# A change to a kernel

A Trainium2 kernel in raw Bass. Each change is traced through the code before it is run; then its result is given, and at the end why.

## The inputs

From the reference program:

~~~python
D_MODEL = 1024
BATCH = 1
SEQ = 1024
DEPTH = 1
PLE_DIM = 256
D_RG = D_MODEL // 2
RG_BLOCKS = 8
RG_BLOCK = D_RG // RG_BLOCKS
CONV_WIDTH = 4
RG_C = 8.0
D_HG = D_MODEL // 2
HG_HEAD_DIM = 128
HG_HEADS = D_HG // HG_HEAD_DIM
HG_CHUNK = 64
D_MIX = D_RG + D_HG
D_IN = 2 * D_RG + 4 * D_HG
EPS = 1e-6
DEPTH_2 = 2
CHUNK = 64
Q_BLOCK = 128
N_A = DEPTH_2 // 2
N_B = DEPTH_2 - N_A
ALPHA = (2.0 * DEPTH_2) ** 0.25
BETA = (8.0 * DEPTH_2) ** -0.25
A_HEAD_DIM = 64
A_HEADS = D_MODEL // A_HEAD_DIM
LORA_W = 64
LORA_A = 64
LORA_G = 128
GN_EPS = 64e-5
B_HEAD_DIM = 64
B_HEADS = D_MODEL // (2 * B_HEAD_DIM)
SUBLN_EPS = 1e-5
REL_BUCKETS = 32
REL_MAX_DIST = 128
D_FF = 4 * D_MODEL
LN_EPS = 1e-5
_drawn_inputs = setup_inputs
def setup_inputs(seed=0):
    out = dict(first_inputs(seed))
    for name, value in second_inputs(seed + 1).items():
        if name != "x":
            out[name + "_2"] = value
    return out
def setup_inputs(seed=0):
    import zlib
    import numpy as np
    out = dict(_drawn_inputs(seed))
    spreads = {}
    factors = {'rg_ba': 8.0,
     'rg_bx': 7.06,
     'hg_lb': 8.0,
     'ple_norm_w': 3.186,
     'b_ple_gate': 3.121,
     'a_w1_2': 8.0,
     'a_w2_2': 8.0,
     'a_a0_2': 7.095,
     'a_k_k_2': 6.255,
     'a_k_a_2': 5.414,
     'a_lnx_g_2': 5.913,
     'a_lnx_b_2': 8.0,
     'b_subln_g_2': 5.21}
    for name, (base, spread) in spreads.items():
        noise = np.random.default_rng([zlib.crc32(name.encode()), seed]).standard_normal(out[name].shape)
        drawn = base * np.exp(spread * noise) if base else spread * noise
        out[name] = __import__('jax').numpy.asarray(drawn.astype(out[name].dtype))
    for name, factor in factors.items():
        out[name] = (out[name] * factor).astype(out[name].dtype)
    return out
~~~

## The kernel

This version passes the check below. Parts that the changes do not touch are left out, as marked.

~~~python
import math
from contextlib import ExitStack
import numpy as np
import concourse.bass as bass
from concourse import mybir
F32, F32R = mybir.dt.float32, mybir.dt.float32r
ALU = mybir.AluOpType
ACT = mybir.ActivationFunctionType
P = 128
T = 1024
D = 1024
KT = D // P
TT = T // P
# ... lines 14 to 24 left out
HEAD = 64
HEADS_A = D // HEAD
# ... lines 27 to 46 left out
class Sig:
    def __init__(self, k, name, step=1):
        self.sem, self.step, self.n, self.at = k.ctx.enter_context(k.nc.semaphore(name)), step, 0, {}
        self.k = k
        k.sigs.append(self)
    def mark(self, key):
        self.n += self.step
        assert self.k.counted or key not in self.at, key
        self.at[key] = self.n
        return self.sem, self.step
    def __call__(self, key):
        return self.sem, (self.at[key] if self.k.counted else self.at.get(key, 0))
class Slots:
# ... lines 60 to 67 left out
    def take(self, key, marks=1):
        i = self.n % len(self.views)
        self.n += 1
        self.slot[key], self.since[key] = i, self.total[i]
        self.total[i] += marks
        self.until[key] = self.total[i]
        return self.views[i]
    def free(self, key):
        return self.read[self.slot[key]].sem, self.since[key]
    def view(self, key):
        return self.views[self.slot[key]]
    def mark(self, key, i=0):
        return self.read[self.slot[key]].mark((key, i))
    def done(self, key):
        return self.read[self.slot[key]].sem, self.until[key]
# ... lines 83 to 86 left out
        self.do, self.past = do, {}
    def wait_ge(self, sem, value):
        if self.past.get(sem.name, 0) < value:
            self.past[sem.name] = value
            self.do.wait_ge(sem, value)
class Counting:
    def then_inc(self, sem, n):
        return self
    def wait_ge(self, sem, value):
        return self
    def matmul(self, *a, **k):
        return self
    def transpose(self, *a, **k):
        return self
    def activation(self, *a, **k):
        return self
# ... lines 103 to 106 left out
    def tensor_tensor(self, *a, **k):
        return self
    def tensor_scalar(self, *a, **k):
        return self
# ... lines 111 to 118 left out
    def reciprocal(self, *a, **k):
        return self
    def memset(self, *a, **k):
        return self
    def dma_start(self, *a, **k):
        return self
# ... lines 125 to 144 left out
    done = [0] * len(sides)
    for at in range(1, steps + 1):
        next(mains)
        for i, (side, n) in enumerate(sides):
# ... lines 149 to 189 left out
class Core:
# ... lines 191 to 201 left out
        self.stats = sb("stats", 96)
# ... lines 203 to 216 left out
        psum = ctx.enter_context(nc.psum_tensor("psum", [P, 4, T], F32))
        self.psum_words = psum[:, :, :].rearrange("p u t -> p (u t)")
        self.ident = self.cst("ident")
        self.mm = Sig(self, "matmuls")
# ... lines 221 to 240 left out
    def bank(self, i, n=1):
# ... lines 242 to 255 left out
        self.blocks, self.before, self.used_by = [], {}, {}
# ... lines 257 to 259 left out
    def add(self, blocks, before=()):
# ... lines 261 to 294 left out
class Product:
# ... lines 296 to 303 left out
    def done(self, n):
        return self.k.mm((self.name, self.h, n))
    def over(self):
        return self.done(self.n - 1)
    def view(self, n, h=None):
        unit = self.k.units.view(self.key(n))
        if self.h is not None:
            return unit[:, half(n % 2)]
        return unit if h is None else unit[:, half(h)]
    def mark(self, n, i=0):
        return self.k.units.mark(self.key(n), i if self.h is None else n % 2)
# ... lines 315 to 323 left out
    def tensor(self, pe, n):
# ... lines 325 to 333 left out
        for kk in range(self.kt):
            for part_ready in self.ready(kk) if n == 0 else ():
                pe.wait_ge(*part_ready)
            for first, part, x in ((kk == 0, low, self.xh), (False, high, self.xl), (False, high, self.xh)):
                for h in self.halves:
                    done = pe.do.matmul(out[:, half(h if self.h is None else n % 2)], part[:, kk, cols], x[:, kk, half(h)],
                                        start=first, stop=kk == self.kt - 1 and part is high and x is self.xh,
                                        skip_group_check=True)
        done.then_inc(*k.mm.mark((self.name, self.h, n)))
        w.used_by[b] = (self.name, self.h, n)
class Norm(Phase):
# ... lines 345 to 348 left out
        self.values = k.stats[:, h * TT // 2:(h + 1) * TT // 2]
# ... lines 350 to 355 left out
    def square(self, ac, i):
# ... lines 357 to 371 left out
    def square_sums(self, pe, out):
        k, name = self.k, self.name
        pe.wait_ge(*k.norm_on_vector((name, "sum", KT - 1)))
        for j in range(TT // 2):
            done = pe.do.matmul(out[:, j:j + 1], self.acc[:, j * P:(j + 1) * P], k.cst("ones", 1), start=True, stop=True,
                                skip_group_check=True)
# ... lines 378 to 392 left out
    def root(self, ac):
# ... lines 394 to 452 left out
class LayerNorm(Norm):
# ... lines 454 to 475 left out
    def vector(self, ve):
        k, name = self.k, self.name
        mean = k.tmp[:, self.hs]
# ... lines 479 to 482 left out
        ve.do.tensor_scalar(mean, out[:, half(0)], 1.0 / D, None, ALU.mult).then_inc(*k.norm_on_vector.mark((name, "mean")))
# ... lines 484 to 586 left out
class InHalf(Phase):
# ... lines 588 to 598 left out
    def scalar(self, ac):
        for n in range(KT):
            self.k.weights.cast(ac, self.product.block(n))
            which, j = divmod(n, JT)
            dst = (self.proj.xa, self.proj.ga)[which][:, j, half(self.h)]
            ac.wait_ge(*self.product.done(n))
            ac.do.activation(dst, self.product.view(n), (ACT.Copy, ACT.Silu)[which]).then_inc(*self.product.mark(n))
# ... lines 606 to 610 left out
class InRest(Phase):
# ... lines 612 to 618 left out
    def turn(self, pe, j):
# ... lines 620 to 622 left out
        pe.wait_ge(*k.units.free(("v_turned", j)))
        for t in range(TT):
            done = pe.do.transpose(out[:, t * P:(t + 1) * P], self.proj.g[:, j % 2, t * P:(t + 1) * P], k.ident)
        done.then_inc(*k.mm.mark(("v_turned", j)))
# ... lines 627 to 632 left out
    def scalar(self, ac):
        k, g = self.k, self.proj.g
        for n in range(self.steps):
# ... lines 636 to 641 left out
            elif which == 2:
                ac.wait_ge(*self.product.done(n))
                if j >= 2:
                    ac.wait_ge(*k.mm(("v_turned", j - 2)))
                ac.do.copy(g[:, j % 2, :], unit).then_inc(*self.product.mark(n))
            elif which == 3:
                ac.wait_ge(*self.product.done(n))
                ac.wait_ge(*k.mm(("v_turned", JT - 1)))
                ac.do.activation(g[:, j, :], unit, ACT.Silu).then_inc(*self.product.mark(n))
            yield
    def vector(self, ve):
# ... lines 653 to 660 left out
        for j in range(JT):
            ve.wait_ge(*k.mm(("v_turned", j)))
            ve.do.tensor_copy(self.proj.v_tok[:, :, j * P:(j + 1) * P], tiles(k.units.view(("v_turned", j)), P)).then_inc(
# ... lines 664 to 669 left out
class SmallVectors:
# ... lines 671 to 678 left out
    def vector(self, ve):
# ... lines 680 to 688 left out
        ve.do.reciprocal(den, den).then_inc(*v.mark("1/den"))
# ... lines 690 to 704 left out
        ve.do.scalar_tensor_tensor(out=y, in0=poly, scalar=2.0, in1=y, op0=ALU.mult, op1=ALU.add).then_inc(*v.mark("softplus"))
# ... lines 706 to 715 left out
        ve.do.reciprocal(top, top).then_inc(*v.mark("1/sum"))
# ... lines 717 to 721 left out
        ac.do.activation(self.z, self.z, ACT.Exp, scale=-1.0).then_inc(*self.on_scalar.mark("z"))
        ac.wait_ge(*self.on_vector("e1"))
        ac.do.activation(self.e, self.e, ACT.Exp).then_inc(*self.on_scalar.mark("e"))
class RgLru:
# ... lines 726 to 728 left out
        self.gate_r, self.gate_i, self.decay, self.mult, self.conv = (k.area(i * T, T) for i in range(8, 13))
# ... lines 730 to 738 left out
    def tensor(self, pe):
        k = self.k
        pe.wait_ge(*self.gates_in((1, 1)))
        for j in range(JT):
            for _ in range(3):
                yield
            for w in range(2):
                unit = k.wide.take(("rg", w, j))
                pe.wait_ge(*self.on_vector(("conv", 0, j)))
                pe.wait_ge(*k.wide.free(("rg", w, j)))
                for h in range(2):
                    done = pe.do.matmul(unit[:, half(h)], self.gates[:, w, j, :], self.conv[:, half(h)], start=True, stop=True,
                                        skip_group_check=True)
# ... lines 752 to 792 left out
    def scalar(self, ac):
        k = self.k
        ac.wait_ge(*self.small.ready())
        for j in range(JT):
# ... lines 797 to 800 left out
            for w, dst, bias in ((0, self.gate_r, "rg_ba"), (1, self.gate_i, "rg_bx")):
                ac.wait_ge(*k.mm(("rg", w, j)))
                ac.do.activation(dst, k.wide.view(("rg", w, j)), ACT.Sigmoid, bias=k.col(bias, j)).then_inc(
# ... lines 804 to 812 left out
            ac.do.activation(self.mult, self.mult, ACT.Sqrt).then_inc(*self.on_scalar.mark(("mult", j)))
# ... lines 814 to 817 left out
class Hgrn2:
# ... lines 819 to 822 left out
        self.values = k.stats[:, TT:2 * TT]
# ... lines 824 to 828 left out
    def tensor(self, pe):
        k, v, a = self.k, self.on_vector, self.on_scalar
        pair = lambda x, t: x[:, t * P:(t + 1) * P]
        for h in range(JT):
# ... lines 833 to 837 left out
            pe.wait_ge(*k.wide.free(("hg_kd", h)))
# ... lines 839 to 843 left out
            pe.wait_ge(*k.wide.free(("hg_scores", h)))
# ... lines 845 to 850 left out
            for s in range(2):
                pe.wait_ge(*k.wide.free((f"hg_add{s}", h)))
# ... lines 853 to 861 left out
            pe.wait_ge(*k.wide.free(("hg_o", h)))
            for t in range(TT):
                o = pair(out, t)
                pe.do.matmul(o, v_h[:, t, :], tiles(self.scores, P)[:, t, :], start=t % 4 == 0, stop=False, skip_group_check=True)
                for s in range(2):
                    done = pe.do.matmul(o[:, s * C:(s + 1) * C], self.states[:, 2 * t + s, :],
                                        q_h[:, t * P + s * C:t * P + (s + 1) * C], start=False, stop=s == 1,
                                        skip_group_check=True)
# ... lines 870 to 872 left out
            pe.wait_ge(*a(("square", h)))
            pe.wait_ge(*k.wide.free(("hg_rstd", h)))
            for j in range(TT):
                done = pe.do.matmul(out[:, j:j + 1], pair(self.key, j), k.cst("ones", 1), start=True, stop=True,
                                    skip_group_check=True)
            done.then_inc(*k.mm.mark(("hg_squares", h)))
            pe.wait_ge(*a(("root", h)))
            for j in range(TT):
                done = pe.do.matmul(pair(out, j), self.values[:, j:j + 1].broadcast_to([P, P]), k.ident, start=True, stop=True,
                                    skip_group_check=True)
# ... lines 883 to 885 left out
    def vector(self, ve):
        k, v, a, key, ke, eb, kd = self.k, self.on_vector, self.on_scalar, self.key, self.ke, self.eb, self.kd
        for h in range(JT):
# ... lines 889 to 933 left out
            ve.do.tensor_scalar(self.values, unit[:, 0:TT], 1.0 / P, EPS, ALU.mult, ALU.add).then_inc(*v.mark(("variance", h)))
            ve.wait_ge(*v(("variance", h)))
            ve.do.reciprocal(self.values, self.values).then_inc(*v.mark(("inverse", h)))
# ... lines 937 to 944 left out
    def scalar(self, ac):
        k, v, a, key, ke, eb, kd = self.k, self.on_vector, self.on_scalar, self.key, self.ke, self.eb, self.kd
        for h in range(JT):
# ... lines 948 to 971 left out
            ac.do.activation(key, k.wide.view(("hg_o", h)), ACT.Square).then_inc(*a.mark(("square", h)))
            ac.wait_ge(*v(("inverse", h)))
            ac.do.activation(self.values, self.values, ACT.Sqrt).then_inc(*a.mark(("root", h)))
# ... lines 975 to 1073 left out
class OutHalf(Phase):
# ... lines 1075 to 1097 left out
    def scalar(self, ac):
        for n in range(KT):
            self.k.weights.cast(ac, self.product.block(n))
            ac.wait_ge(*self.product.read(n))
            self.norm.square(ac, n)
# ... lines 1103 to 1152 left out
class Gate(Phase):
# ... lines 1154 to 1168 left out
    def scalar(self, ac):
        k, h = self.k, self.h
        for n in range(KT + 1):
# ... lines 1172 to 1178 left out
            if n:
                ac.wait_ge(*self.out.added((h, n - 1)))
                self.norm.square(ac, n - 1)
# ... lines 1182 to 1201 left out
class MixProj:
    NAMES = ("r", "k", "a", "w", "v", "g")
    MIX = {"r": 0, "w": 1, "k": 2, "v": 3, "a": 4, "g": 5}
    def __init__(self, k, out):
# ... lines 1206 to 1216 left out
        self.spilled, self.lora_in_ready = [Sig(k, f"spilled_{h}", 16) for h in ("a", "b")], Sig(k, "lora_in", 16)
        self.stored = [Sig(k, f"scratch{i}_stored", 16) for i in range(4)]
        self.on_scalar, self.on_vector = Sig(k, "mix_on_scalar"), Sig(k, "mix_on_vector")
# ... lines 1220 to 1225 left out
        before = [out.gate_product[h].over for h in range(2)]
        for m in ("r", "k", "v", "g"):
            for h in range(2):
# ... lines 1229 to 1232 left out
                else:
                    product = self.products[m, h] = Product(k, m, each(a["w_" + m]), parts.ready, h)
                before[h] = product.over
        for h in range(2):
            self.products["g", h] = Product(k, "g", each(a["g2"]), lambda kk, h=h: [k.low_v(("g_hidden", h))], h, src=self.g_hidden,
# ... lines 1238 to 1271 left out
    def own_part(self, ac, m, h, j, dst):
# ... lines 1273 to 1275 left out
        ac.do.activation(dst, k.x_t[:, j, half(h)], ACT.Copy, scale=self.rest[:, i * KT + j:i * KT + j + 1]).then_inc(
            *self.on_scalar.mark(("own", m, h, j)))
    def shifted_part(self, ve, m, h, j, dst):
        k, first, last = self.k, 1 - h, (h + 1) * HALF
        ve.wait_ge(*self.on_scalar(("own", m, h, j)))
        ve.do.scalar_tensor_tensor(out=dst[:, first:], in0=k.x_t[:, j, h * HALF + first - 1:last - 1],
                                   scalar=k.col("a_mu_2", self.MIX[m] * KT + j), in1=dst[:, first:], op0=ALU.mult,
                                   op1=ALU.add).then_inc(*self.on_vector.mark(("mixed", m, h, j)))
class Rest(Phase):
# ... lines 1285 to 1291 left out
    def sync(self, sp):
        mix, k = self.mix, self.mix.k
        sp.wait_ge(*mix.out.ple_product.over())
        for dst, src in ((mix.lora_in, "lora_in"), (mix.lora_out, "lora_out")):
            sp.do.dma_start(dst, k.a[src]).then_inc(*mix.lora_in_ready.mark(src))
# ... lines 1297 to 1361 left out
class MixHalf(Phase):
# ... lines 1363 to 1376 left out
    def evacuate(self, eng, n):
        dst, earlier = self.mix.staged((self.m, self.h, n))
# ... lines 1379 to 1381 left out
        return dst, self.product.view(n)
# ... lines 1383 to 1398 left out
class LowIn(Phase):
# ... lines 1400 to 1406 left out
    def tensor(self, pe):
# ... lines 1408 to 1410 left out
        pe.wait_ge(*k.units.free((m, "hidden")))
        for h in range(2):
            for kk in range(KT):
                pe.wait_ge(*mix.on_vector(("mixed", m, h, kk)))
                done = pe.do.matmul(unit[rows, half(h)], tiles(mix.lora_in, P)[:, kk, rows], mix.plain[:, kk, half(h)],
                                    start=kk == 0, stop=kk == KT - 1, skip_group_check=True)
# ... lines 1417 to 1427 left out
class LowOut(Phase):
# ... lines 1429 to 1431 left out
    def tensor(self, pe):
        k, m, rows, mix = self.k, self.m, self.rows, self.mix
        pe.wait_ge(*k.units.done((m, "hidden")))
        for n in range(KT):
            unit = k.units.take((m, n), 2)
            pe.wait_ge(*k.units.free((m, n)))
            for h in range(2):
                done = pe.do.matmul(unit[:, half(h)], mix.lora_out[rows, n * P:(n + 1) * P], mix.hidden[rows, half(h)], start=True,
                                    stop=True, skip_group_check=True)
            done.then_inc(*k.mm.mark((m, n)))
            yield
    def scalar(self, ac):
        k, m, mix = self.k, self.m, self.mix
        for n in range(KT):
            ac.wait_ge(*k.mm((m, n)))
            for h in range(2):
                dst, earlier = mix.staged((m, h, n))
                ac.wait_ge(*earlier)
                ac.do.activation(dst, k.units.view((m, n))[:, half(h)], ACT.Sigmoid, bias=k.col(f"a_{m}0_2", n)).then_inc(
                    *k.units.mark((m, n), h))
            yield
    def vector(self, ve):
        k, mix = self.k, self.mix
        for n in range(KT if self.m == "w" else 0):
            ve.wait_ge(*k.units.done((self.m, n)))
            for h in range(2):
                dst, _ = mix.staged((self.m, h, n))
                ve.do.tensor_scalar(dst, dst, -math.exp(-0.5), None, ALU.mult).then_inc(*mix.on_vector.mark(("w", h, n)))
# ... lines 1460 to 1493 left out
                                ALU.subtract).then_inc(*k.low_v.mark(("g_hidden", h)))
            yield
    def gpsimd(self, po):
        self.k.weights.lower(po, self.products[0].first)
        yield
class Recurrence(Phase):
    def __init__(self, k, proj):
        self.k, self.proj = k, proj
        self.y_t = k.x_t
        used = [0]
        def take(n):
            used[0] += n
            assert used[0] <= k.arena_words
            return k.area(used[0] - n, n)
        self.r_, self.k_, self.a_, self.w_, self.v_, self.g_ = (take(T) for _ in range(6))
        self.kk_, self.ec_, self.en_, self.t_ = (take(T) for _ in range(4))
        self.f1, self.f2 = take(T), take(T)
        self.ar = [take(2 * T) for _ in range(2)]
        self.bk = take(2 * T)
        self.m = [take(2 * T) for _ in range(3)]
        self.bt = [take(T) for _ in range(3)]
        self.vu = [take(T) for _ in range(3)]
        self.state = tiles(take(T), P)
        self.l_c = [take(HALF) for _ in range(2)]
        self.fg_c = [take(T) for _ in range(2)]
        self.a_c = [take(HALF) for _ in range(2)]
        self.q_c = [take(HALF) for _ in range(2)]
        self.inv, self.rhs, self.y_tok = take(T), take(T), take(T)
        self.dec = [k.small[:, i * 2 * KT:(i + 1) * 2 * KT] for i in range(2)]
        self.norms, self.mean, self.var = k.stats[:, 16:32], k.stats[:, 32:48], k.stats[:, 48:64]
        self.both = [slice(0, C), slice(C, P)]
        self.ru = k.bank(0, 2)
        self.side = Slots(k, "side", [k.bank(b) for b in (2, 3)])
        self.main = Slots(k, "main", [k.bank(b) for b in range(4, 8)])
        self.loaded, self.g_loaded = Sig(k, "wkv_in", 16), Sig(k, "wkv_g_in", 16)
        self.ew, self.ea = Sig(k, "wkv_prepared_v"), Sig(k, "wkv_prepared_s")
        self.masked, self.inv_v, self.inv_p = Sig(k, "wkv_masked"), Sig(k, "wkv_inverse_v"), Sig(k, "wkv_level")
        self.chain_v, self.chain_s = Sig(k, "wkv_state"), Sig(k, "wkv_chain_s")
        self.out_v, self.out_s = Sig(k, "wkv_out_v"), Sig(k, "wkv_out_s")
        self.zeroed = Sig(k, "wkv_zeroed")
    def chunk(self, t, c):
        return 2 * t + c
    def block(self, v, j, c):
        return v[:, (j * 2 + c) * P:(j * 2 + c + 1) * P]
    def hv(self, v, h):
        return v[:, half(h)]
    def fgv(self, c):
        return [tiles(self.hv(self.fg_c[c], i), C) for i in range(2)]
    def sync(self, sp):
        k, flat = self.k, lambda name, t: self.proj.scratch[name][t].rearrange("p j c -> p (j c)")
        for key in self.proj.order[-4:]:
            sp.wait_ge(*self.proj.stored[self.proj.place[key] % 4](key))
        sp.wait_ge(*self.proj.over())
        sp.wait_ge(*self.proj.lora_in_ready("lora_out"))
        def load(t):
            if t:
                for of in (self.ew(("bk_k", t - 1)), self.side.done(("bonus", t - 1, 1)), self.ew(("dec", t - 1)), self.ew(("ar_r", t - 1)),
                           k.mm(("v_turned", "wkv", t - 1, 1)), self.ea(("e2", t - 1))):
                    sp.wait_ge(*of)
            for name, dst in (("w", self.w_), ("k", self.k_), ("a", self.a_), ("r", self.r_), ("v", self.v_)):
                sp.do.dma_start(dst, flat(name, t)).then_inc(*self.loaded.mark((name, t)))
        def load_g(t):
            if t:
                sp.wait_ge(*self.out_v(("y", t - 1)))
            sp.do.dma_start(self.g_, flat("g", t)).then_inc(*self.g_loaded.mark(t))
        load(0)
        for t in range(TT):
            if t + 1 < TT:
                load(t + 1)
            if t:
                load_g(t - 1)
        load_g(TT - 1)
        yield
    def elementwise_pe(self, pe, t):
        k, heads = self.k, self.k.cst("head_ones")
        yield
        yield
        bank = self.side.take(("norms", t))
        pe.wait_ge(*self.ea(("square", t)))
        pe.wait_ge(*self.side.free(("norms", t)))
        for j in range(TT):
            done = pe.do.matmul(bank[:, 2 * j:2 * j + 2], self.t_[:, j * P:(j + 1) * P], heads[:, ::HEAD], start=True, stop=True,
                                skip_group_check=True)
        done.then_inc(*k.mm.mark(("norms", t)))
        yield
        yield
        for h in range(2):
            bank = self.side.take(("norms_back", t, h))
            pe.wait_ge(*self.ew(("norms", t)))
            pe.wait_ge(*self.side.free(("norms_back", t, h)))
            values = self.norms[:, h * KT:(h + 1) * KT]
            for j in range(4):
                for i in range(2):
                    done = pe.do.matmul(bank[i * HEAD:(i + 1) * HEAD, j * P:(j + 1) * P],
                                        values[:, 2 * j + i:2 * j + i + 1].broadcast_to([P, HEAD]), k.ident, start=True,
                                        stop=True, skip_group_check=True)
            done.then_inc(*k.mm.mark(("norms_back", t, h)))
        for _ in range(7):
            yield
        for h in range(2):
            bank = self.side.take(("bonus", t, h))
            pe.wait_ge(*self.ew(("rk", t)))
            pe.wait_ge(*self.side.free(("bonus", t, h)))
            pe.do.matmul(bank, heads, self.hv(self.t_, h), start=True, stop=True, skip_group_check=True).then_inc(
                *k.mm.mark(("bonus", t, h)))
        yield
    def elementwise_ve(self, ve, t):
        k, ew, ea = self.k, self.ew, self.ea
        pairs, chunks = lambda v: tiles(v, P), lambda v: tiles(v, C)
        spread_w = lambda name: spread(k.cols(name, KT), P)
        ar4, bk4 = (v.rearrange("p (j w s) -> p j w s", w=2, s=C) for v in (self.ar[t % 2], self.bk))
        r_, k_, a_, w_, v_, kk_, ec_, en_, t_ = (self.r_, self.k_, self.a_, self.w_, self.v_, self.kk_, self.ec_, self.en_, self.t_)
        yield
        ve.wait_ge(*self.loaded(("v", t)))
        ve.do.tensor_tensor_scan(ec_, k.reset, w_, 0.0, ALU.mult, ALU.add).then_inc(*ew.mark(("sum", t)))
        ve.do.tensor_tensor(pairs(kk_), pairs(k_), spread_w("a_k_k_2"), ALU.mult).then_inc(*ew.mark(("kk0", t)))
        yield
        ve.wait_ge(*ew(("sum", t)))
        ve.do.tensor_tensor(w_, ec_, w_, ALU.subtract).then_inc(*ew.mark(("before", t)))
        yield
        ve.wait_ge(*self.side.done(("norms", t)))
        ve.do.tensor_scalar(self.norms, self.norms, 1e-12, None, ALU.max).then_inc(*ew.mark(("norms_max", t)))
        ve.wait_ge(*ew(("norms_max", t)))
        ve.do.reciprocal(self.norms, self.norms).then_inc(*ew.mark(("norms", t)))
        yield
        for h in range(2):
            ve.wait_ge(*k.mm(("norms_back", t, h)))
            ve.do.tensor_tensor(self.hv(kk_, h), self.hv(kk_, h), self.side.view(("norms_back", t, h)), ALU.mult).then_inc(
                *self.side.mark(("norms_back", t, h)))
        yield
        ve.wait_ge(*self.side.done(("norms_back", t, 1)))
        ve.do.scalar_tensor_tensor(out=t_, in0=a_, scalar=1.0, in1=k_, op0=ALU.subtract, op1=ALU.mult).then_inc(*ew.mark(("k0", t)))
        ve.wait_ge(*ew(("k0", t)))
        ve.do.tensor_tensor(pairs(t_), pairs(t_), spread_w("a_k_a_2"), ALU.mult).then_inc(*ew.mark(("k1", t)))
        yield
        ve.wait_ge(*ew(("k1", t)))
        ve.do.tensor_tensor(k_, k_, t_, ALU.add).then_inc(*ew.mark(("k2", t)))
        if t >= 2:
            ve.wait_ge(*k.mm(("rhs", t - 2, 1)))
        ve.wait_ge(*ea(("e1", t)))
        ve.do.scalar_tensor_tensor(out=ar4[:, :, 0, :], in0=chunks(kk_), scalar=-1.0, in1=chunks(w_), op0=ALU.mult,
                                   op1=ALU.mult).then_inc(*ew.mark(("ar_a", t)))
        yield
        ve.wait_ge(*ea(("e2", t)))
        ve.do.tensor_tensor(ar4[:, :, 1, :], chunks(r_), chunks(ec_), ALU.mult).then_inc(*ew.mark(("ar_r", t)))
        if t >= 2:
            ve.wait_ge(*self.state_done(t - 2, 1))
        ve.do.tensor_copy(self.dec[t % 2], chunks(ec_)[:, :, C - 1]).then_inc(*ew.mark(("dec", t)))
        yield
        ve.wait_ge(*ew(("k2", t)))
        ve.do.tensor_tensor(t_, kk_, a_, ALU.mult).then_inc(*ew.mark(("b0", t)))
        ve.wait_ge(*ew(("b0", t)))
        ve.wait_ge(*ea(("e0", t)))
        if t:
            ve.wait_ge(*k.mm(("bt", t - 1, 1, 1)))
        ve.do.tensor_tensor(bk4[:, :, 0, :], chunks(t_), chunks(en_), ALU.mult).then_inc(*ew.mark(("bk_b", t)))
        yield
        ve.wait_ge(*ew(("k2", t)))
        ve.do.tensor_tensor(bk4[:, :, 1, :], chunks(k_), chunks(en_), ALU.mult).then_inc(*ew.mark(("bk_k", t)))
        ve.wait_ge(*ew(("bk_b", t)))
        ve.do.tensor_tensor(t_, r_, k_, ALU.mult).then_inc(*ew.mark(("rk0", t)))
        yield
        ve.wait_ge(*ew(("rk0", t)))
        ve.do.tensor_tensor(pairs(t_), pairs(t_), spread_w("a_r_k_2"), ALU.mult).then_inc(*ew.mark(("rk", t)))
        yield
        for spilled in self.proj.spilled:
            ve.wait_ge(*spilled("x"))
        y_here = self.y_t[:, :, t * P:(t + 1) * P]
        for h in range(2):
            ve.wait_ge(*k.mm(("bonus", t, h)))
            ve.do.tensor_tensor(y_here[:, 4 * h:4 * h + 4, :], pairs(self.side.view(("bonus", t, h))),
                                pairs(v_)[:, 4 * h:4 * h + 4, :], ALU.mult).then_inc(*self.side.mark(("bonus", t, h)))
        yield
    def elementwise_ac(self, ac, t):
        k, ew, ea = self.k, self.ew, self.ea
        yield
        ac.wait_ge(*ew(("kk0", t)))
        if t:
            ac.wait_ge(*k.mm(("bonus", t - 1, 1)))
        ac.do.activation(self.t_, self.kk_, ACT.Square).then_inc(*ea.mark(("square", t)))
        ac.wait_ge(*ew(("sum", t)))
        ac.do.activation(self.en_, self.ec_, ACT.Exp, scale=-1.0).then_inc(*ea.mark(("e0", t)))
        yield
        ac.wait_ge(*k.mm(("norms", t)))
        ac.do.activation(self.norms, self.side.view(("norms", t))[:, 0:HEADS_A], ACT.Sqrt).then_inc(*self.side.mark(("norms", t)))
        yield
        yield
        ac.wait_ge(*ew(("before", t)))
        ac.do.activation(self.w_, self.w_, ACT.Exp).then_inc(*ea.mark(("e1", t)))
        ac.do.activation(self.ec_, self.ec_, ACT.Exp).then_inc(*ea.mark(("e2", t)))
        for _ in range(9):
            yield
    def nothing(self, eng, t):
        for _ in range(13):
            yield
    def scores_pe(self, pe, t):
        k, ar, main = self.k, self.ar[t % 2], self.main
        pe.wait_ge(*self.ew(("ar_r", t)))
        pe.wait_ge(*self.ew(("bk_k", t)))
        for c in range(2):
            for h in range(2):
                for s in range(2):
                    bank, rows = main.take(("scores", t, c, h, s)), self.both[s]
                    pe.wait_ge(*main.free(("scores", t, c, h, s)))
                    for i in range(4):
                        done = pe.do.matmul(bank[:, i * P:(i + 1) * P], self.block(self.bk, 4 * h + i, c)[rows, :],
                                            self.block(ar, 4 * h + i, c)[rows, :], start=True, stop=True, skip_group_check=True)
                    done.then_inc(*k.mm.mark(("scores", t, c, h, s)))
                    yield
            for h in range(2):
                bank = main.take(("bt", t, c, h))
                pe.wait_ge(*main.free(("bt", t, c, h)))
                for i in range(4):
                    done = pe.do.transpose(bank[:, i * P:(i + 1) * P], self.block(self.bk, 4 * h + i, c), k.ident)
                done.then_inc(*k.mm.mark(("bt", t, c, h)))
                yield
        for h in range(2):
            bank = main.take(("v_turned", t, h))
            pe.wait_ge(*self.loaded(("v", t)))
            pe.wait_ge(*main.free(("v_turned", t, h)))
            for i in range(4):
                done = pe.do.transpose(bank[:, i * P:(i + 1) * P], self.v_[:, (4 * h + i) * P:(4 * h + i + 1) * P], k.ident)
            done.then_inc(*k.mm.mark(("v_turned", "wkv", t, h)))
            yield
    def scores_ve(self, ve, t):
        k = self.k
        for c in range(2):
            n = self.chunk(t, c)
            m4 = self.m[n % 3].rearrange("p (j s n) -> p s j n", s=2, n=P)
            if n >= 3:
                ve.wait_ge(*k.mm(("y", *divmod(n - 3, 2))))
            for h in range(2):
                for s in range(2):
                    key = ("scores", t, c, h, s)
                    ve.wait_ge(*k.mm(key))
                    ve.do.tensor_tensor(m4[:, s, 4 * h:4 * h + 4, :], tiles(self.main.view(key), P), repeat(k.cst("wkv"), 4),
                                        ALU.mult).then_inc(*self.masked.mark(key))
                    yield
            for h in range(2):
                yield
        for h in range(2):
            yield
    def scores_ac(self, ac, t):
        k = self.k
        for c in range(2):
            n = self.chunk(t, c)
            if t:
                ac.wait_ge(*self.inv_p((LEVELS - 1, t - 1, c)))
# ... lines 1742 to 1750 left out
            for h in range(2):
                ac.wait_ge(*k.mm(("bt", t, c, h)))
                ac.do.copy(self.hv(self.bt[n % 3], h), self.main.view(("bt", t, c, h))).then_inc(*self.main.mark(("bt", t, c, h)))
                yield
        for h in range(2):
            ac.wait_ge(*k.mm(("v_turned", "wkv", t, h)))
            for c in range(2):
# ... lines 1758 to 1761 left out
                ac.do.copy(self.hv(self.vu[n % 3], h)[C:P, :], self.main.view(("v_turned", t, h))[self.both[c], :]).then_inc(
                    *(self.main.mark(("v_turned", t, h)) if c else self.chain_s.mark(("v", t, h))))
# ... lines 1764 to 1766 left out
    def product(self, pe, key, lhs_t, rhs):
        bank = self.main.take(key)
        pe.wait_ge(*self.main.free(key))
        for j in range(KT):
            for rows in self.both:
                done = pe.do.matmul(bank[rows, j * C:(j + 1) * C], lhs_t[rows, j, :], rhs[rows, j, :], start=True, stop=True,
                                    skip_group_check=True)
# ... lines 1774 to 1865 left out
    def chain_pe(self, pe, t):
        k, ar, ru = self.k, self.ar[t % 2], self.ru
        head = lambda v, h: v[:, h * C:(h + 1) * C]
        for c in range(2):
# ... lines 1870 to 1877 left out
            pe.wait_ge(*self.main.done(("v_turned", t, 1)))
            for j in range(KT):
                pe.do.matmul(ru[:, j * P:(j + 1) * P], self.block(ar, j, c), self.state[:, j, :], start=j % 4 == 0, stop=False,
                             skip_group_check=True)
            for h in range(HEADS_A):
                done = pe.do.matmul(head(ru, h)[0:C], m[:, h * P:h * P + C], head(vu, h), start=False, stop=True,
                                    skip_group_check=True)
# ... lines 1885 to 1888 left out
            for h in range(HEADS_A):
                done = pe.do.matmul(head(ru, h)[0:C], head(self.inv, h)[rows], head(self.rhs, h)[rows], start=True, stop=True,
                                    skip_group_check=True)
# ... lines 1892 to 1895 left out
            for g in range(2):
                bank = self.side.take(("update", t, c, g))
                pe.wait_ge(*self.side.free(("update", t, c, g)))
                for h in range(8 * g, 8 * g + 8):
                    done = pe.do.matmul(bank[self.both[h % 2], (h - 8 * g) * C:(h - 8 * g + 1) * C], head(bt, h), head(vu, h),
                                        start=True, stop=True, skip_group_check=True)
                done.then_inc(*k.mm.mark(("update", t, c, g)))
            yield
            for h in range(HEADS_A):
                done = pe.do.matmul(head(ru, h)[C:P], m[:, h * P + C:(h + 1) * P], head(vu, h), start=False, stop=True,
                                    skip_group_check=True)
# ... lines 1907 to 1926 left out
    def chain_ve(self, ve, t):
        k, v = self.k, self.chain_v
        decay = self.dec[t % 2].rearrange("p (j c) -> p j c", c=2)
        for c in range(2):
            yield
            yield
            for g in range(2):
                ve.wait_ge(*k.mm(("update", t, c, g)))
                for i, s in enumerate(self.both):
                    sv = self.state[s, 4 * g:4 * g + 4, s]
                    ve.do.tensor_tensor(sv, sv, tiles(self.side.view(("update", t, c, g)), P)[s, :, s], ALU.add).then_inc(
                        *(self.side.mark(("update", t, c, g)) if i else v.mark(("added", t, c, g))))
                    ve.wait_ge(*(self.side.done(("update", t, c, g)) if i else v(("added", t, c, g))))
# ... lines 1940 to 1943 left out
    def finish_pe(self, pe, t):
# ... lines 1945 to 1949 left out
        for h in range(2):
            bank = self.side.take(("y_turned", t, h))
            pe.wait_ge(*self.out_v(("normed", t)))
            pe.wait_ge(*self.side.free(("y_turned", t, h)))
            for i in range(4):
                done = pe.do.transpose(bank[:, i * P:(i + 1) * P], self.f1[:, (4 * h + i) * P:(4 * h + i + 1) * P], k.ident)
# ... lines 1956 to 1959 left out
    def finish_ve(self, ve, t):
        k, v = self.k, self.out_v
        by_head = lambda x: tiles(x, HEAD)
        ve.wait_ge(*self.chain_s(("y", t, 1)))
        ve.do.reduce_sum(self.mean, by_head(self.y_tok), mybir.AxisListType.X).then_inc(*v.mark(("sum", t)))
        ve.wait_ge(*v(("sum", t)))
        ve.do.tensor_scalar(self.mean, self.mean, 1.0 / HEAD, None, ALU.mult).then_inc(*v.mark(("mean", t)))
        yield
        ve.wait_ge(*v(("mean", t)))
        if t:
            ve.wait_ge(*k.mm(("y_turned", t - 1, 1)))
        ve.do.tensor_tensor(by_head(self.f1), by_head(self.y_tok), spread(self.mean, HEAD), ALU.subtract).then_inc(
            *v.mark(("centred", t)))
        yield
        ve.wait_ge(*self.out_s(("square", t)))
        ve.do.reduce_sum(self.var, by_head(self.f2), mybir.AxisListType.X).then_inc(*v.mark(("squares", t)))
        ve.wait_ge(*v(("squares", t)))
        ve.do.tensor_scalar(self.var, self.var, 1.0 / HEAD, GN_EPS, ALU.mult, ALU.add).then_inc(*v.mark(("variance", t)))
        ve.wait_ge(*v(("variance", t)))
        ve.do.reciprocal(self.var, self.var).then_inc(*v.mark(("inverse", t)))
        yield
        ve.wait_ge(*self.out_s(("root", t)))
        ve.do.tensor_tensor(by_head(self.f1), by_head(self.f1), spread(self.var, HEAD), ALU.mult).then_inc(*v.mark(("normed", t)))
# ... lines 1983 to 1986 left out
        ve.wait_ge(*self.side.done(("y_turned", t, 1)))
        ve.do.tensor_tensor(tiles(self.f2, P), tiles(self.f2, P), y_here, ALU.add).then_inc(*v.mark(("bonus", t)))
        yield
        ve.wait_ge(*v(("bonus", t)))
        ve.wait_ge(*self.g_loaded(t))
        ve.do.tensor_tensor(y_here, tiles(self.f2, P), tiles(self.g_, P), ALU.mult).then_inc(*v.mark(("y", t)))
        yield
    def finish_ac(self, ac, t):
# ... lines 1995 to 1999 left out
        ac.do.activation(self.f2, self.f1, ACT.Square).then_inc(*self.out_s.mark(("square", t)))
        yield
        ac.wait_ge(*self.out_v(("inverse", t)))
        ac.do.activation(self.var, self.var, ACT.Sqrt).then_inc(*self.out_s.mark(("root", t)))
        yield
        yield
        for h in range(2):
# ... lines 2007 to 2009 left out
            for i in range(4):
                j = 4 * h + i
                ac.do.activation(self.f2[:, j * P:(j + 1) * P], self.side.view(("y_turned", t, h))[:, i * P:(i + 1) * P], ACT.Identity,
                                 scale=k.col("a_lnx_g_2", j), bias=k.col("a_lnx_b_2", j)).then_inc(
                    *(self.side.mark(("y_turned", t, h)) if i == 3 else self.out_s.mark(("moved", t, j))))
# ... lines 2015 to 2063 left out
class AddBranch:
    def __init__(self, k, name, which, w, branch, branch_ready, residual, stored, over):
# ... lines 2066 to 2069 left out
        self.on_vector = Sig(k, f"{name}_on_vector")
# ... lines 2071 to 2156 left out
class Mlp:
    def __init__(self, k, layer, earlier, split):
# ... lines 2159 to 2163 left out
        self.on_vector = Sig(k, f"{self.name}_on_vector")
# ... lines 2165 to 2181 left out
class Up(Phase):
# ... lines 2183 to 2193 left out
    def scalar(self, ac):
        k, mlp, g = self.k, self.mlp, self.g
        for n in range(KT):
# ... lines 2197 to 2206 left out
            for h in self.product.halves:
                ac.wait_ge(*mlp.on_vector(("square", g, n, h)))
# ... lines 2209 to 2333 left out
class Values(Phase):
# ... lines 2335 to 2337 left out
    def sync(self, sp):
        k, proj = self.k, self.proj
        for n in range(KT + 1):
            if n < KT:
                k.weights.fetch(sp, self.product.block(n))
            if n:
                sp.wait_ge(*k.units.done(("v_turned", "attn", n - 1)))
                sp.do.dma_start(proj.v_store[n - 1], k.x_t[:, n - 1, :]).then_inc(*proj.v_stored[(n - 1) % 2].mark(n - 1))
            yield
    def turn(self, pe, j):
# ... lines 2348 to 2350 left out
        pe.wait_ge(*k.units.free(key))
# ... lines 2352 to 2361 left out
    def scalar(self, ac):
        k = self.k
        for n in range(KT):
            k.weights.cast(ac, self.product.block(n))
            ac.wait_ge(*self.product.done(n))
            if n >= 2:
                ac.wait_ge(*k.mm(("v_turned", "attn", n - 2)))
# ... lines 2369 to 2384 left out
class Queries(Phase):
# ... lines 2386 to 2396 left out
    def scalar(self, ac):
        for n in range(KT):
# ... lines 2399 to 2401 left out
            ac.do.activation(self.proj.q_t[:, n, :], self.product.view(n), ACT.Copy, scale=HEAD ** -0.5).then_inc(
# ... lines 2403 to 2408 left out
class Heads(Phase):
# ... lines 2410 to 2442 left out
    def sync(self, sp):
        k = self.k
        sp.wait_ge(*self.proj.q.over())
        for dst, src in ((self.one_hot, k.a["one_hot"]), (self.rel, k.a["rel_bias"]),
                         (self.lam, k.a["lam"].broadcast_to([P, 4 * HEAD]))):
            sp.do.dma_start(dst, src).then_inc(*self.bias_in.mark(src.tensor.name))
# ... lines 2449 to 2466 left out
    def tensor(self, pe):
        k, third = self.k, LINE // 3
        pe.wait_ge(*self.bias_in(self.k.a["lam"].tensor.name))
        for h in range(HEADS_B):
            for i in range(3):
                unit = k.units.take(("line", h, i))
                pe.wait_ge(*k.units.free(("line", h, i)))
                pe.do.matmul(unit[:, 0:third], self.rel[:, h:h + 1].broadcast_to([BUCKETS, P]),
                             self.one_hot[:, i * third:(i + 1) * third], start=True, stop=True, skip_group_check=True).then_inc(
# ... lines 2476 to 2482 left out
    def scores_pe(self, pe, h, b):
        k, n, q = self.k, self.n(b), self.q[(self.at(h, b) // 2) % 2]
        at = slice((b % 2) * P, (b % 2 + 1) * P)
        for s in range(2):
# ... lines 2487 to 2490 left out
            pe.wait_ge(*self.score.free((h, b, s)))
            for w in (1, 0):
                for c0 in range(0, n, HALF):
                    done = pe.do.matmul(unit[:, c0:min(c0 + HALF, n)], q[:, s, w, at],
                                        self.proj.k_parts[:, 2 * h + s, c0:min(c0 + HALF, n)], start=w == 1, stop=w == 0,
                                        skip_group_check=True)
            done.then_inc(*k.mm.mark(("scored", h, b, s)))
    def turn_pe(self, pe, h, b):
# ... lines 2499 to 2501 left out
        pe.wait_ge(*self.turn_unit.free((h, b)))
# ... lines 2503 to 2505 left out
    def weigh_pe(self, pe, h, b):
        k, attn = self.k, self.turned[self.at(h, b) % 2]
        bank = self.out.take((h, b))
        pe.wait_ge(*self.turn_unit.done((h, b)))
        pe.wait_ge(*self.v_in[h % 2](h))
        pe.wait_ge(*self.out.free((h, b)))
        for j in range(b + 1):
            done = pe.do.matmul(bank[:, 0:P], attn[:, j * P:(j + 1) * P], tiles(self.v[h % 2], P)[:, j, :], start=j == 0, stop=j == b,
                                skip_group_check=True)
        done.then_inc(*k.mm.mark(("weighed", h, b)))
    def give_back_pe(self, pe, h, b):
# ... lines 2517 to 2521 left out
        pe.wait_ge(*self.turn_unit.free(("o", h)))
# ... lines 2523 to 2569 left out
    def weigh_ac(self, ac, h, b):
# ... lines 2571 to 2576 left out
        if b == TT - 1:
            ac.wait_ge(*self.on_vector(("inverse", h)))
            ac.do.activation(self.rstd, self.rstd, ACT.Sqrt).then_inc(*self.on_scalar.mark(("root", h)))
    def vector(self, ve):
        k, lam, v = self.k, self.lam, self.on_vector
        ve.wait_ge(*self.bias_in(k.a["lam"].tensor.name))
        for i in range(2):
            ve.do.tensor_tensor(lam[:, i * HEAD:(i + 1) * HEAD], lam[:, 2 * i * HEAD:(2 * i + 1) * HEAD],
                                lam[:, (2 * i + 1) * HEAD:(2 * i + 2) * HEAD], ALU.mult).then_inc(*v.mark(("lam", i)))
            ve.wait_ge(*v(("lam", i)))
        ve.do.reduce_sum(self.dots, tiles(lam[:, 0:2 * HEAD], HEAD), mybir.AxisListType.X).then_inc(*v.mark("dots"))
# ... lines 2588 to 2613 left out
    def combine_ve(self, ve, h, b):
# ... lines 2615 to 2618 left out
        ve.do.reciprocal(inv, total).then_inc(*v.mark(("inv", h, b)))
        ve.wait_ge(*v(("inv", h, b)))
        ve.do.scalar_tensor_tensor(out=ratio, in0=inv[:, 1:2], scalar=self.nlam, in1=total[:, 0:1], op0=ALU.mult,
                                   op1=ALU.mult).then_inc(*v.mark(("ratio", h, b)))
        ve.wait_ge(*v(("ratio", h, b)))
        ve.do.scalar_tensor_tensor(out=rows[0][:, 0:n], in0=rows[1][:, 0:n], scalar=ratio, in1=rows[0][:, 0:n], op0=ALU.mult,
                                   op1=ALU.add).then_inc(*v.mark(("combined", h, b)))
    def weigh_ve(self, ve, h, b):
# ... lines 2627 to 2632 left out
        if b == TT - 1:
            ve.wait_ge(*self.on_scalar(("square", h, b)))
            if h:
                ve.wait_ge(*v(("normed", h - 1)))
            ve.do.tensor_scalar(self.rstd, self.sums, 1.0 / (2 * HEAD), SUBLN_EPS, ALU.mult, ALU.add).then_inc(
                *v.mark(("variance", h)))
            ve.wait_ge(*v(("variance", h)))
            ve.do.reciprocal(self.rstd, self.rstd).then_inc(*v.mark(("inverse", h)))
# ... lines 2641 to 2690 left out
def phases_of(k):
# ... lines 2692 to 2696 left out
    wkv = Recurrence(k, mix)
# ... lines 2698 to 2701 left out
    heads = Heads(k, attn)
# ... lines 2703 to 2805 left out
~~~

## The check

Each version is built for the chip and then run in the instruction-level simulator with its race detector on. The run must end, and the outputs must be finite and agree with the reference within bounds. A version can fail by a data race, a semaphore race, a deadlock, NaN or inf, wrong values, a read of memory that it has not written, or a refusal by the build. The simulator fills memory that was never written with NaN and refuses most reads of bytes that still belong to an earlier tile. The race detector takes semaphore waits and drains, with what follows from them, as order. Queue order serves between TensorE's matmuls and transposes, except in the row-tile case below; on another engine it does not order a compute instruction's write after an earlier compute instruction's read, whatever the distance. It also counts as data races, when nothing orders them, two engines on one PSUM bank and 32-partition quadrant, reads included; two matmuls from different row tiles of one tiling mode into one bank and quadrant; and two Pool instructions in which different Q7 cores both read or both write the same 16 partitions, the cores being counted from each operand's start partition. A wait on an engine's compute instruction covers its earlier compute instructions. Most reads of SBUF or PSUM bytes last written under another tensor's name are refused, padding included.

## Change 1, to the kernel above

~~~diff
--- before.py
+++ after.py
@@ -1520,7 +1520,7 @@
         self.q_c = [take(HALF) for _ in range(2)]
         self.inv, self.rhs, self.y_tok = take(T), take(T), take(T)
         self.dec = [k.small[:, i * 2 * KT:(i + 1) * 2 * KT] for i in range(2)]
-        self.norms, self.mean, self.var = k.stats[:, 16:32], k.stats[:, 32:48], k.stats[:, 48:64]
+        self.mean, self.var = k.stats[:, 32:48], k.stats[:, 48:64]
         self.both = [slice(0, C), slice(C, P)]
         self.ru = k.bank(0, 2)
         self.side = Slots(k, "side", [k.bank(b) for b in (2, 3)])
@@ -1568,26 +1568,14 @@
         k, heads = self.k, self.k.cst("head_ones")
         yield
         yield
-        bank = self.side.take(("norms", t))
-        pe.wait_ge(*self.ea(("square", t)))
-        pe.wait_ge(*self.side.free(("norms", t)))
-        for j in range(TT):
-            done = pe.do.matmul(bank[:, 2 * j:2 * j + 2], self.t_[:, j * P:(j + 1) * P], heads[:, ::HEAD], start=True, stop=True,
-                                skip_group_check=True)
-        done.then_inc(*k.mm.mark(("norms", t)))
-        yield
-        yield
         for h in range(2):
-            bank = self.side.take(("norms_back", t, h))
-            pe.wait_ge(*self.ew(("norms", t)))
-            pe.wait_ge(*self.side.free(("norms_back", t, h)))
-            values = self.norms[:, h * KT:(h + 1) * KT]
-            for j in range(4):
-                for i in range(2):
-                    done = pe.do.matmul(bank[i * HEAD:(i + 1) * HEAD, j * P:(j + 1) * P],
-                                        values[:, 2 * j + i:2 * j + i + 1].broadcast_to([P, HEAD]), k.ident, start=True,
-                                        stop=True, skip_group_check=True)
-            done.then_inc(*k.mm.mark(("norms_back", t, h)))
+            bank = self.side.take(("norms", t, h))
+            pe.wait_ge(*self.ea(("square", t)))
+            pe.wait_ge(*self.side.free(("norms", t, h)))
+            pe.do.matmul(bank, heads, self.hv(self.t_, h), start=True, stop=True, skip_group_check=True).then_inc(
+                *k.mm.mark(("norms", t, h)))
+        yield
+        yield
         for _ in range(7):
             yield
         for h in range(2):
@@ -1611,17 +1599,15 @@
         ve.wait_ge(*ew(("sum", t)))
         ve.do.tensor_tensor(w_, ec_, w_, ALU.subtract).then_inc(*ew.mark(("before", t)))
         yield
-        ve.wait_ge(*self.side.done(("norms", t)))
-        ve.do.tensor_scalar(self.norms, self.norms, 1e-12, None, ALU.max).then_inc(*ew.mark(("norms_max", t)))
-        ve.wait_ge(*ew(("norms_max", t)))
-        ve.do.reciprocal(self.norms, self.norms).then_inc(*ew.mark(("norms", t)))
-        yield
         for h in range(2):
-            ve.wait_ge(*k.mm(("norms_back", t, h)))
-            ve.do.tensor_tensor(self.hv(kk_, h), self.hv(kk_, h), self.side.view(("norms_back", t, h)), ALU.mult).then_inc(
-                *self.side.mark(("norms_back", t, h)))
-        yield
-        ve.wait_ge(*self.side.done(("norms_back", t, 1)))
+            ve.wait_ge(*k.mm(("norms", t, h)))
+            ve.do.tensor_scalar(self.hv(t_, h), self.side.view(("norms", t, h)), 1e-24, None, ALU.max).then_inc(
+                *self.side.mark(("norms", t, h)))
+        yield
+        ve.wait_ge(*ea(("root", t)))
+        ve.do.tensor_tensor(kk_, kk_, t_, ALU.mult).then_inc(*ew.mark(("kk", t)))
+        yield
+        ve.wait_ge(*ew(("kk", t)))
         ve.do.scalar_tensor_tensor(out=t_, in0=a_, scalar=1.0, in1=k_, op0=ALU.subtract, op1=ALU.mult).then_inc(*ew.mark(("k0", t)))
         ve.wait_ge(*ew(("k0", t)))
         ve.do.tensor_tensor(pairs(t_), pairs(t_), spread_w("a_k_a_2"), ALU.mult).then_inc(*ew.mark(("k1", t)))
@@ -1674,8 +1660,9 @@
         ac.wait_ge(*ew(("sum", t)))
         ac.do.activation(self.en_, self.ec_, ACT.Exp, scale=-1.0).then_inc(*ea.mark(("e0", t)))
         yield
-        ac.wait_ge(*k.mm(("norms", t)))
-        ac.do.activation(self.norms, self.side.view(("norms", t))[:, 0:HEADS_A], ACT.Sqrt).then_inc(*self.side.mark(("norms", t)))
+        for h in range(2):
+            ac.wait_ge(*self.side.done(("norms", t, h)))
+        ac.do.activation(self.t_, self.t_, ACT.Sqrt).then_inc(*ea.mark(("root", t)))
         yield
         yield
         ac.wait_ge(*ew(("before", t)))
~~~

### Trace

1. The hunks in order.
 - `__init__`: drops `self.norms` (`k.stats[:, 16:32]`); `mean` and `var` keep their columns.
 - `elementwise_pe`: the eight narrow products and the `norms_back` broadcasts go. In their place are two full-bank products, `heads` by `self.hv(self.t_, h)`, keys `("norms", t, h)`, in side banks 2 and 3.
 - `elementwise_ve`: max 1e-12, `reciprocal` and the per-half multiply go. In their place are max 1e-24 from PSUM into `t_`, then `kk_ * t_` behind `ea(("root", t))`. A new mark `("kk", t)` gates `k0`.
 - `elementwise_ac`: Sqrt now runs in place on all of `t_`, behind `side.done` of both halves, and marks `("root", t)`.

2. Are any uses of the removed names left? `self.norms` was used only in the four replaced places among the printed lines. `ew(("norms", t))`, `("norms_max", t)` and `("norms_back", t, h)` were waited on only there as well. Yields in `elementwise_pe`: before 2+1+1+7+1 = 12, after 2+1+1+7+1 = 12. In `elementwise_ve` two yields replace two, and in `elementwise_ac` the count is unchanged.

3. Is the new product legal, and what does it give? `bank` is one bank of 512 fp32 columns, `heads` is the 128-wide constant, and `self.hv(self.t_, h)` is [128, 512]. The `bonus` product has the same form. It fills one bank exactly, with start and stop both true. By the name `head_ones`, and because the old code took `heads[:, ::HEAD]` for two head sums, column m holds ones over the 64 rows of m's head. The result at (m, token) is the sum of kk squared over m's head, already broadcast to every channel. That layout matches `kk_`, so no second broadcast is needed.

4. Is `t_` ordered through its new chain? AC writes Square and marks `square`; PE waits on `ea(("square", t))`; VE waits on `k.mm(("norms", t, h))` before it writes half h. For t=0, h=0: VE may write columns 0 to 511 while PE reads columns 512 to 1023 for h=1, which is disjoint. For h=1 its own wait covers the second read. AC then waits on `self.side.done(("norms", t, h))` for both, so Sqrt sees both halves written. Square at t=1 waits on `k.mm(("bonus", 0, 1))`, the last reader of the previous `t_`. At t=7 the chain is the same.

5. Is `kk_` ordered? Square reads it on AC, and the new multiply writes it behind `ea(("root", t))`, a later AC instruction, whose wait covers Square. `kk0` was written by VE, and AC waited on it before Square, so that write is ordered by the same chain. After the multiply, `ve.wait_ge(*ew(("kk", t)))` stands before `k0` overwrites `t_`, closing the read-then-write on VE. Later reads of `kk_` in `ar_a` and `b0` follow that wait.

6. Side slots: two takes where three were. Each take has one mark, and VE makes one mark per half through `self.side.mark(("norms", t, h))`. The two keys fall in different slots because consecutive takes alternate. AC no longer touches these banks, so PE and VE are the only parties, ordered by `k.mm` and `side.free`. Counts agree.

7. Can AC's new wait close a cycle? AC's root is in its third segment and waits on VE's max in VE's fourth segment. Before, the dependence ran the other way, from AC to VE. Within the elementwise work alone: Square, PE product, VE max, AC root, VE multiply, with no cycle. VE's earlier segments need only the load, `sum` and their own marks. With interleaved main work, VE instructions before the max might need AC work placed after root. The interleaving lines and the grouping of sides are left out, so this stays open and is not a finding.

8. Is the PSUM read legal? `tensor_scalar` has one PSUM tensor input and an fp32 SBUF output, as the Trainium skill's PSUM page permits for VectorE. The Sqrt input is at least 1e-24, so Sqrt itself is safe, and 1e-24 is 1e-12 squared, which keeps the clamp equivalent.

9. What is the arithmetic? Old: norms = sqrt(S), max with 1e-12, `ve.do.reciprocal(self.norms, self.norms)`, broadcast, multiply, so kk = kk0 / sqrt(S). New: `t_ = max(S, 1e-24)`, then `ACT.Sqrt`, so `t_` = sqrt(S), then `ve.do.tensor_tensor(kk_, kk_, t_, ALU.mult)`. That is kk = kk0 * sqrt(S). Does anything invert it? Between the max and the multiply stand only Sqrt and the waits; the `tensor_scalar` has `None` as its second scalar. No reciprocal or divide remains on this path. The normalisation is inverted: a head whose norm is N gets a vector of length N*N, not 1.

10. Where does this go? `ar_a` holds -kk times a decay factor, and `bk_b` holds kk*a times exp(-sum). The scores contain their dot products, so entries of the a-b block scale by N to the fourth power. That block feeds the inverse levels and the state chain of 64-token chunks. With unit kk, the step matrix I - a*kk*kk^T is bounded; with length N*N one direction has the factor 1 - a*N^4.

11. How large is N? It is the norm over 64 channels of k times `a_k_k_2`, that is 8 times their rms, and `a_k_k_2` is multiplied by 6.255. The base draw is not printed. If the base is near one and k has rms near 0.5, N is about 8*6*0.5 = 24, and N^4 about 330000. Even with alignment between tokens of only about 1/8, each dependent token contributes a factor around 10^4. Ten tokens then pass the fp32 limit of about 3e38, inside the first chunk of 64, and inf minus inf in the inverse or the state gives NaN. With a base far below one, N could stay under one and the result would be finite but wrong.

12. Weighing. Orders on `t_`, `kk_` and the side banks close. The missing reciprocal is certain on every schedule and reaches the output. A cycle through AC's moved wait is only possible, resting on left-out lines. Between the two numerical endings, the 6.255 factor on the key scale and the fourth-power growth through repeated products make overflow in the recurrence the likelier first symptom, with finite wrong values the near alternative.

Verdict before the run: it produces NaN or inf (chance of passing: 2 in 100).

### Result

The version produced NaN or inf.

~~~text
NonfiniteError: psum has 1 nonfinite elements, 0.0030517578125%
~~~

## Trying a fix

Step 9 found this fault: `kk_` is multiplied by sqrt(S), since the removed `reciprocal` has no successor. Steps 10 and 11 lead to the message's 1 nonfinite element in `psum`. A repair can invert `t_` between `("root", t)` and the multiply; VectorE already owns `t_` there.

~~~diff
--- before.py
+++ after.py
@@ -1606,4 +1606,6 @@
         yield
         ve.wait_ge(*ea(("root", t)))
+        ve.do.reciprocal(t_, t_).then_inc(*ew.mark(("norms", t)))
+        ve.wait_ge(*ew(("norms", t)))
         ve.do.tensor_tensor(kk_, kk_, t_, ALU.mult).then_inc(*ew.mark(("kk", t)))
         yield
~~~

After `ea(("root", t))`, `t_` is at least about 1e-12, so its reciprocal is finite and `kk_` regains unit head length. The wait on `("norms", t)` orders the in-place write before the multiply, and that key is free on `ew`. The remaining risk is what NaN may have hidden: the Sqrt waits on a VectorE instruction one segment later, and both side banks stay taken until then, so interleaved work could close a cycle. Chance of passing: 75 in 100.

The patched version passed the check.

The pass bears the cause out: `reciprocal` on `t_`, with its mark and wait, cures the fault and keeps the full-bank products. The cycle that the forecast left open did not occur in this run. The patch gives up nothing of the change, but it adds an in-place VectorE pass over the 1024 columns of `t_`, where the old code inverted 16. The patched version was not run on a chip.

## Why change 1 failed

The deciding rule is arithmetic in the code: multiplying by a root normalises only if the sum or its root has been inverted before the multiply. Before the change, `ve.do.reciprocal(self.norms, self.norms)` did this on the head norms, ahead of their broadcast by `norms_back`. The first overflowing product is not identified. A chip would be harmed too: the missing inverse gives wrong `kk_` there by the same arithmetic. Whether a chip's first symptom would be inf is not run.

The trace in hindsight. The forecast was right, and step 9 decided it. One statement is false: step 6 says that AC no longer touches the side banks and that PE and VE are the only parties. `finish_ac` still reads them through `self.side.view(("y_turned", t, h))`; only AC's read of the norms went, and this does not bear on the fault. The recount holds: 12 yields before and after in `elementwise_pe`, three takes cut to two, 24⁴ = 331776, and an eighth of that is about 41000, so ten factors of 10⁴ exceed 3e38. Step 11 rested on a guessed base and key size, and left out the factor a. The result settles its choice between overflow and finite wrong values, but not its path through the left-out inverse levels. Step 7's possible cycle rested on left-out interleaving. The failing run ended on a nonfinite value, so it could not settle that. The patched version keeps AC's Sqrt behind VE's max in the same segments and ran to the end, so the check met no such cycle.

To carry over. When a normalisation is rebuilt from sum, clamp, root and multiply, write out the final factor as a formula and check that the inverse survives. Layout and waits can all be right while the quotient has become a product.
